# A change to a kernel

A Trainium2 kernel in Tile. Each change is traced through the code before it is run; then its result is given, and at the end why.

## The reference

~~~python
import numpy as np
def setup_inputs():
    n = 32
    c = 128
    h = 256
    w = 256
    return {'x': np.random.randn(n, c, h, w).astype(np.float32), 'kernel_size': 2, 'stride': 2}
def reference(x: np.ndarray, kernel_size: int, stride: int) -> np.ndarray:
    n, c, h, w = x.shape
    h_out = (h - kernel_size) // stride + 1
    w_out = (w - kernel_size) // stride + 1
    output = np.zeros((n, c, h_out, w_out), dtype=np.float32)
    for i in range(h_out):
        for j in range(w_out):
            h_start = i * stride
            w_start = j * stride
            window = x[:, :, h_start:h_start + kernel_size, w_start:w_start + kernel_size].copy()
            output[:, :, i, j] = np.mean(window, axis=(2, 3))
    return output
import numpy as _np_drawn
_drawn = setup_inputs
def setup_inputs():
    _np_drawn.random.seed(216353527)
    return _drawn()
~~~

## The kernel

This version passes the check below.

~~~python
from contextlib import ExitStack
import concourse.bass as bass
import concourse.tile as tile
from concourse import bass_utils, mybir
from concourse._compat import with_exitstack
@with_exitstack
def kernel_body(
    ctx: ExitStack,
    tc: tile.TileContext,
    x: bass.AP,
    kernel_size: bass.AP,
    stride: bass.AP,
    out: bass.AP,
):
    nc = tc.nc
    P = nc.NUM_PARTITIONS
    n, c, h, w = x.shape
    k = int(kernel_size)
    s = int(stride)
    h_out = (h - k) // s + 1
    w_out = (w - k) // s + 1
    R = n * c * h_out
    units = R // P if R % P == 0 else 0
    if k == 2 and s == 2 and h % 2 == 0 and w == 256 and units >= 1024:
        _pool_2x2(ctx, tc, x, out, units)
    else:
        _generic_pool(ctx, tc, x, out, k, s, n, c, h, w, h_out, w_out)
TILE = 32
def _pool_2x2(ctx, tc, x, out, units):
    nc = tc.nc
    P = nc.NUM_PARTITIONS
    f32 = mybir.dt.float32
    w = x.shape[3]
    w_out = w // 2
    sp, act, dve = nc.sync, nc.scalar, nc.vector
    xv = x.rearrange("n c (ho a) w -> (n c ho) (a w)", a=2)
    ov = out.rearrange("n c ho wo -> (n c ho) wo")
    in_pool = ctx.enter_context(tc.tile_pool(name="inp", bufs=2))
    out_pool = ctx.enter_context(tc.tile_pool(name="outp", bufs=3))
    ins = [in_pool.tile([P, TILE, 2 * w], f32, name="in_tile") for _ in range(2)]
    res = [out_pool.tile([P, TILE, w_out], f32, name="res") for _ in range(3)]
    def sem(name):
        return ctx.enter_context(nc.semaphore(name))
    loaded, free, stored = [[sem(f"{n}{b}") for b in range(2)] for n in ("loaded", "free", "stored")]
    halfway, summed, scaled, held, tail = [sem(n) for n in ("halfway", "summed", "scaled", "held", "tail")]
    def take(engine, sem, n=1):
        engine.wait_ge(sem, n)
        engine.sem_inc(sem, -n)
    def block(r0, g):
        rows = slice(r0, r0 + g * P)
        return xv[rows].rearrange("(p g) f -> p g f", p=P), ov[rows].rearrange("(p g) f -> p g f", p=P)
    whole, rest = divmod(units - 1, TILE)
    rest += 1
    xt = xv[0:whole * TILE * P].rearrange("(t p g) f -> t p g f", p=P, g=TILE)
    ot = ov[0:whole * TILE * P].rearrange("(t p g) f -> t p g f", p=P, g=TILE)
    parts, a = [], 0
    while a < rest:
        b = rest if rest - a <= 4 else a + (rest - a) // 2
        parts.append((a, b, sem(f"part{len(parts)}")))
        a = b
    def load(t, b):
        sp.dma_start(out=ins[b], in_=xt[t]).then_inc(loaded[b], 16)
    def sums(it, dst):
        dve.tensor_add(out=it[:, :, 0:w], in0=it[:, :, 0:w], in1=it[:, :, w:]).then_inc(halfway)
        take(dve, halfway)
        dve.tensor_add(out=dst, in0=it[:, :, 0:w:2], in1=it[:, :, 1:w:2]).then_inc(summed)
    def tile_sums(b):
        take(dve, stored[b], 16)
        take(dve, loaded[b], 16)
        sums(ins[b], res[b])
    def scale(dst, done=scaled):
        act.mul(out=dst, in_=dst, mul=0.25).then_inc(done)
    def scale_store(t, b, landed):
        take(act, summed)
        act.sem_inc(free[b])
        scale(res[b])
        take(act, scaled)
        act.dma_start(out=ot[t], in_=res[b]).then_inc(landed, 16)
    with tc.tile_critical():
        load(0, 0)
        load(1, 1)
        pairs = (whole - 2) // 2
        with sp.Fori(2, 2 + 2 * pairs, 2) as i:
            for b in range(2):
                take(sp, free[b])
                load(i + b, b)
        for t in range(2 + 2 * pairs, whole):
            take(sp, free[t % 2])
            load(t, t % 2)
        take(sp, free[whole % 2])
        it, dst = ins[whole % 2], res[2]
        for a, b, part in parts:
            sp.dma_start(out=it[:, a:b], in_=block((whole * TILE + a) * P, b - a)[0]).then_inc(part, 16)
        take(sp, held)
        sp.dma_start(out=ot[whole - 1], in_=res[(whole - 1) % 2]).then_inc(tail, 16)
        for b in range(2):
            dve.sem_inc(stored[b], 16)
        with dve.Fori(0, whole // 2):
            for b in range(2):
                tile_sums(b)
        if whole % 2:
            tile_sums(0)
        for a, b, part in parts:
            take(dve, part, 16)
            sums(it[:, a:b], dst[:, a:b])
        scale_store(0, 0, stored[0])
        pairs = (whole - 3) // 2
        with act.Fori(1, 1 + 2 * pairs, 2) as i:
            for b in (1, 0):
                scale_store(i + 1 - b, b, stored[b])
        for t in range(1 + 2 * pairs, whole - 1):
            scale_store(t, t % 2, stored[t % 2] if t < whole - 2 else tail)
        take(act, summed)
        scale(res[(whole - 1) % 2], held)
        for a, b, _ in parts:
            take(act, summed)
            scale(dst[:, a:b])
            take(act, scaled)
            act.dma_start(out=block((whole * TILE + a) * P, b - a)[1], in_=dst[:, a:b]).then_inc(tail, 16)
        take(sp, tail, 16 * (len(parts) + 2))
def _generic_pool(ctx, tc, x, out, k, s, n, c, h, w, h_out, w_out):
    nc = tc.nc
    P = nc.NUM_PARTITIONS
    planes = n * c
    xp = x.rearrange("n c h w -> (n c) h w")
    op = out.rearrange("n c ho wo -> (n c) ho wo")
    if h_out <= 0 or w_out <= 0 or planes == 0:
        return
    max_in_bytes_per_part = 48 * 1024
    def rows_for(bi):
        return (bi - 1) * s + k
    BI = 1
    while BI < h_out and rows_for(BI + 1) * w * 4 <= max_in_bytes_per_part:
        BI += 1
    inv = 1.0 / float(k * k)
    pool = ctx.enter_context(tc.tile_pool(name="gen", bufs=2))
    for p0 in range(0, planes, P):
        pn = min(P, planes - p0)
        for i0 in range(0, h_out, BI):
            bi = min(BI, h_out - i0)
            rows_needed = rows_for(bi)
            in_t = pool.tile([P, rows_for(BI), w], mybir.dt.float32, name="g_in")
            nc.sync.dma_start(
                out=in_t[:pn, :rows_needed, :],
                in_=xp[p0 : p0 + pn, i0 * s : i0 * s + rows_needed, :],
            )
            acc = pool.tile([P, BI, w_out], mybir.dt.float32, name="g_acc")
            first = True
            for di in range(k):
                for dj in range(k):
                    src = in_t[
                        :pn,
                        di : di + (bi - 1) * s + 1 : s,
                        dj : dj + (w_out - 1) * s + 1 : s,
                    ]
                    if first:
                        nc.vector.tensor_copy(out=acc[:pn, :bi, :], in_=src)
                        first = False
                    else:
                        nc.vector.tensor_add(
                            out=acc[:pn, :bi, :], in0=acc[:pn, :bi, :], in1=src
                        )
            nc.scalar.mul(out=acc[:pn, :bi, :], in_=acc[:pn, :bi, :], mul=inv)
            nc.scalar.dma_start(
                out=op[p0 : p0 + pn, i0 : i0 + bi, :], in_=acc[:pn, :bi, :]
            )
_INS = ['x', 'kernel_size', 'stride']
_OUTS = [((32, 128, 128, 128), 'float32')]
_NUMBERS = {'kernel_size': 2, 'stride': 2}
def kernel(**inputs):
    import numpy as _np
    import concourse.bacc as _bacc
    import concourse.tile as _tile
    from concourse import mybir as _mybir
    from concourse.bass_utils import run_bass_kernel_spmd as _run
    nc = _bacc.Bacc("TRN2", target_bir_lowering=False, num_devices=1)
    arrays, args = {}, []
    for name in _INS:
        if name in _NUMBERS:
            args.append(_NUMBERS[name])
            continue
        a = _np.ascontiguousarray(inputs[name])
        if a.dtype.kind in "iu":
            a = a.astype(_np.int64)
        arrays[f"in_{name}_dram"] = a
        args.append(nc.dram_tensor(f"in_{name}_dram", a.shape, _mybir.dt.from_np(a.dtype), kind="ExternalInput").ap())
    for i, (shape, dtype) in enumerate(_OUTS):
        dt = _mybir.dt.from_np(_np.dtype(dtype))
        args.append(nc.dram_tensor(f"out_{i}_dram", shape, dt, kind="ExternalOutput").ap())
    with _tile.TileContext(nc) as tc:
        kernel_body(tc, *args)
    r = _run(nc, [arrays], core_ids=[0])
    got = tuple(r.results[0][f"out_{i}_dram"] for i in range(len(_OUTS)))
    return got[0]
~~~

## The check

Each version is built for the chip and then run in the instruction-level simulator with its race detector on. The run must end, and the outputs must be finite and agree with the reference within bounds. A version can fail by a data race, a semaphore race, a deadlock, NaN or inf, wrong values, a read of memory that it has not written, or a refusal by the build. The simulator fills memory that was never written with NaN and refuses most reads of bytes that still belong to an earlier tile. Tile gives a tile its slot at its first write; tiles of one tag take their slots in the order in which the code first writes them, while other ready work may be reordered; a deadlock over slots is found when the kernel is built.

## Change 1, to the kernel above

~~~diff
--- before.py
+++ after.py
@@ -42,7 +42,9 @@
     def sem(name):
         return ctx.enter_context(nc.semaphore(name))
     loaded, free, stored = [[sem(f"{n}{b}") for b in range(2)] for n in ("loaded", "free", "stored")]
-    halfway, summed, scaled, held, tail = [sem(n) for n in ("halfway", "summed", "scaled", "held", "tail")]
+    halfway, summed, scaled, held, ended, tail = [
+        sem(n) for n in ("halfway", "summed", "scaled", "held", "ended", "tail")
+    ]
     def take(engine, sem, n=1):
         engine.wait_ge(sem, n)
         engine.sem_inc(sem, -n)
@@ -77,7 +79,8 @@
         take(act, scaled)
         act.dma_start(out=ot[t], in_=res[b]).then_inc(landed, 16)
     with tc.tile_critical():
-        load(0, 0)
+        for p in (slice(0, P, 4), slice(1, P, 2), slice(2, P, 4)):
+            sp.dma_start(out=ins[0][p], in_=xt[0][p]).then_inc(loaded[0], 16)
         load(1, 1)
         pairs = (whole - 2) // 2
         with sp.Fori(2, 2 + 2 * pairs, 2) as i:
@@ -95,6 +98,7 @@
         sp.dma_start(out=ot[whole - 1], in_=res[(whole - 1) % 2]).then_inc(tail, 16)
         for b in range(2):
             dve.sem_inc(stored[b], 16)
+        take(dve, loaded[0], 32)
         with dve.Fori(0, whole // 2):
             for b in range(2):
                 tile_sums(b)
@@ -114,10 +118,18 @@
         scale(res[(whole - 1) % 2], held)
         for a, b, _ in parts:
             take(act, summed)
-            scale(dst[:, a:b])
-            take(act, scaled)
-            act.dma_start(out=block((whole * TILE + a) * P, b - a)[1], in_=dst[:, a:b]).then_inc(tail, 16)
-        take(sp, tail, 16 * (len(parts) + 2))
+            to = block((whole * TILE + a) * P, b - a)[1]
+            if b < rest:
+                scale(dst[:, a:b])
+                take(act, scaled)
+                act.dma_start(out=to, in_=dst[:, a:b]).then_inc(tail, 16)
+            else:
+                scale(dst[:, a:b], ended)
+                for k, engine in enumerate((act, sp)):
+                    engine.wait_ge(ended, 1)
+                    engine.dma_start(out=to[k::2], in_=dst[k::2, a:b]).then_inc(tail, 16)
+        take(sp, tail, 16 * (len(parts) + 3))
+        sp.sem_inc(ended, -1)
 def _generic_pool(ctx, tc, x, out, k, s, n, c, h, w, h_out, w_out):
     nc = tc.nc
     P = nc.NUM_PARTITIONS
~~~

### Trace

**Step 1. The hunks.**
- Hunk 1 adds a semaphore `ended` beside `halfway, summed, scaled, held, tail`.
- Hunk 2 splits `load(0, 0)` into three SP DMAs over stepped partition sets of `ins[0]`. Each increments `loaded[0]` by 16.
- Hunk 3 adds `take(dve, loaded[0], 32)` before the DVE loop.
- Hunk 4 splits the last part's store in two halves, on ACT and SP. Both wait on `ended`, the `tail` total becomes `len(parts) + 3`, and `ended` is lowered at the end.

**Step 2. The numbers.** The rows are 32·128·128 = 524288, so `units` = 4096. `divmod(4095, 32)` gives `whole` = 127 and 31, and `rest` becomes 32. The parts are (0,16), (16,24), (24,28) and (28,32), four in all. The SP loop has `pairs` = 62 and loads tiles 2 to 125, then tile 126 goes to slot 0. `whole % 2` = 1, so the parts go to `ins[1]`. No tile grows.

**Step 3. Do the three slices cover tile 0?** `slice(0, P, 4)` has 32 partitions (0 mod 4), `slice(1, P, 2)` has 64 (the odd ones), and `slice(2, P, 4)` has 32 (2 mod 4). They are disjoint and together make 128. The source `xt[0][p]` takes the same `p`, so each partition gets its own rows. The partition step stands in dim 0, where the DMA rules want it, and each partition is one contiguous run of 32·512 fp32, 64 KiB. The descriptor count is far below 65,535 per engine. Nothing here leaves bytes of `ins[0]` unwritten.

**Step 4. Does `loaded[0]` balance?** The first three DMAs add 48. DVE takes 32, then `tile_sums(0)` executes `take(dve, stored[b], 16)` and `take(dve, loaded[b], 16)`. That totals 48 before the first read of `ins[0]`. Load 2 adds 16 only after SP takes `free[0]`, which ACT raises after `summed` of tile 0, so after both takes. Trip 1 of the loop then consumes load 2's 16, and a middle trip is the same. After the loop of 63 trips, `tile_sums(0)` takes tile 126's. The increments are 48 + 63·16 and the takes 32 + 64·16, which are equal. No hang follows, and by count all of tile 0 has landed before the add.

**Step 5. What can meet the first wait?** The added line is `engine.wait_ge(sem, 32)` with `engine.sem_inc(sem, -32)`. Three DMAs, each worth 16, are in flight on that one semaphore with no wait between them. Is it fixed which of them bring it to 32? They share the SP queue, but the Trainium skill's DMA page says completion is not FIFO per issuing engine. Each DMA's sixteen engines post their +1 separately. So 32 may come from DMAs 0 and 1, from 0 and 2, or from fractions of all three. The wait can be met by different increments.

**Step 6. Is the decrement ordered with the rest?** `sem_inc(loaded[0], -32)` runs once 32 is seen, while up to 16 increments are still pending. No wait orders these against the decrement or against the threshold. The second take of 16 restores the total, so the data is safe arithmetically. The race detector, however, judges each wait, and the first one is ambiguous. The same DMA page advises one semaphore per in-flight slot because early completions of one DMA fill another's count.

**Step 7. Does the unchanged code already rely on such a wait?** `take(sp, tail, ...)` gathers many unordered DMAs, but it asks for their whole sum, so only the full set meets it. `stored[b]` and `loaded[1]` have one DMA in flight at a time. The parts each have their own semaphore. `summed` can stand at 2 when ACT takes 1, but its increments come from DVE alone, a strict FIFO, so the first meets the first wait. A partial threshold over several unordered DMAs is therefore new in this change.

**Step 8. Is `ended` sound?** The last part's `scale(dst[:, a:b], ended)` raises it to 1 after the multiply completes. ACT and SP both use `engine.wait_ge(ended, 1)` without lowering it, so both pass. On SP the order is `take(sp, held)`, the store of tile 126, the wait on `ended`, then the DMA. ACT does not depend on that SP DMA, so no cycle appears. The final `sp.sem_inc(ended, -1)` follows the `tail` wait. ACT's half increments `tail` only after ACT passed its own wait, so the decrement is ordered after both waits.

**Step 9. Does the `tail` total fit?** Three parts give 48, the two halves 32, tile 126 from SP 16, and tile 125, which takes `tail` since t < 125 is false, 16. The sum is 112 = 16·7 = 16·(4+3). It is met only by all of them.

**Step 10. Are the halves complete, and is the name `k` harmless?** `to[k::2]` with `dst[k::2, a:b]` for k = 0 and 1 covers even and odd partitions with matching rows. `k` is not otherwise read in `_pool_2x2`. Both reads of `res[2]` follow its final multiply, and their DRAM targets are disjoint.

**Step 11. Weighing.** Coverage, sums, `tail` and `ended` all close. What stays open is the wait for 32 of 48 on `loaded[0]`, which different DMA completions can satisfy and whose decrement is concurrent with a third DMA's increments. Values would come out right if no detector looked. The ambiguity exists on every build, at the first DVE wait. A detector that treats DMAs of one queue as ordered, or judges only memory accesses, would let it through. The forecast is a semaphore race.

Verdict before the run: it fails with a semaphore race (chance of passing: 33 in 100).

### Result

The version failed with a semaphore race.

~~~text
SemaphoreRace: DVE (I-100) waits for semaphore $100 loaded0 >= 32, which can be met by SP (I-68) (incremented it to 16), SP (I-69) (incremented it to 32) and also by SP (I-69) (incremented it to 32), SP (I-70) (incremented it to 48): on hardware the wait may pass after either.
~~~

## Trying a fix

Step 5 found this: I-100 is the added `take(dve, loaded[0], 32)`, and I-68, I-69 and I-70 are the three slice loads, reaching 16, 32 and 48. The repair must wait for all 48 and leave 16 for `tile_sums(0)`.

~~~diff
--- before.py
+++ after.py
@@ -99,5 +99,6 @@
         for b in range(2):
             dve.sem_inc(stored[b], 16)
-        take(dve, loaded[0], 32)
+        take(dve, loaded[0], 48)
+        dve.sem_inc(loaded[0], 16)
         with dve.Fori(0, whole // 2):
             for b in range(2):
~~~

Only all three loads together reach 48, so the first wait has one way to be met. DVE then lowers `loaded[0]` to 0 and raises it to 16, which the first take in the loop consumes, as with the seeded `stored[b]`. Load 2 comes only after `free[0]`, behind that take. The total still closes. The remaining risk is a fault in the `ended` or `tail` lines that the first error hid; both counts close by the trace. Chance of passing: 88 in 100.

The patched version passed the check.

The run confirms that a single wait for the whole sum removes the race; the patched version was not run on a chip. The patch cures the ambiguous wait and gives up nothing of the change: the three slices still run with no wait between them. It does not change when `ins[0]` may be read, since DVE needed all 48 before its first add already. The `ended` and `tail` hunks passed with it, but no run tested them alone. No other printed place needs mending.

## Why change 1 failed

The rule that decides the case is the checker's: a wait must not be one that different increments can meet. An increment that the wait does not count is safe if it is ordered after the wait or after the increments that the wait counts; the third load's increments are ordered after neither. The Trainium skill's DMA page supplies the ground, as step 5 says. Before the change a single DMA filled tile 0, and the wait of 16 was its full count.

By the code's arithmetic a chip would not read stale data (not run), provided increments and decrements are not lost: `take(dve, loaded[b], 16)` needs the rest of the 48 before `ins[0]` is read.

The trace in hindsight. The forecast of a semaphore race was right. Step 5 decided it: a wait for part of what three unordered DMAs add. Step 4's balance holds: 48 + 63·16 = 1056 and 32 + 64·16 = 1056. Step 6 rightly kept the data safe while the wait stayed ambiguous. Step 9's 112 recounts as 48 + 32 + 16 + 16.

Step 11's doubt, whether the detector treats DMAs of one queue as ordered or judges only memory accesses, is settled by the message: it does neither here. The pass of the patched version, which keeps `ended`, the 112 on `tail` and the sliced loads, agrees with steps 3, 8, 9 and 10 in the simulator only.

To carry over. When one load is split into several DMAs on one semaphore, check that each wait asks for the full sum of those in flight, unless the increments it leaves out are ordered after the wait or after those it counts. Without such an order, a partial threshold followed by a second take can keep the data safe and still be a semaphore race.
